# A change to a kernel

A Trainium2 kernel in raw Bass. Each change is traced through the code before it is run; then its result is given, and at the end why.

## The inputs

From the reference program:

~~~python
D_MODEL = 1024
BATCH = 1
SEQ = 256
DEPTH = 2
N_Q_HEADS = 8
N_KV_HEADS = 2
HEAD_DIM = 128
Q_GROUP = N_Q_HEADS // N_KV_HEADS
ATTN_WIDTH = N_Q_HEADS * HEAD_DIM
KV_WIDTH = N_KV_HEADS * HEAD_DIM
ROPE_AXIS_DIM = HEAD_DIM // 2
ROPE_THETA = 10000.0
GRID_W = 64
Q_BLOCK = 128
LRU_WIDTH = D_MODEL
LRU_BLOCKS = 8
LRU_BLOCK_W = LRU_WIDTH // LRU_BLOCKS
CONV_WIDTH = 4
CONV_PAD_LEFT = 2
CONV_PAD_RIGHT = 1
LRU_C = 8.0
N_BRANCHES = 2
IN_WIDTH = ATTN_WIDTH + 2 * KV_WIDTH + 2 * LRU_WIDTH + N_BRANCHES * D_MODEL
D_FF = 2816
N_EXPERTS = 8
TOP_K = 2
EXPERT_FF = 3584
N_DENSE = (DEPTH + 1) // 2
N_MOE = DEPTH // 2
N_MOD = 6
NORM_EPS = 1e-6
MEM_LEN = 256
MLA_HEADS = 6
MLA_NOPE = 64
MLA_ROPE = 32
MLA_V = 64
MLA_Q_RANK = 256
MLA_KV_RANK = 128
DIFF_HEADS = 6
DIFF_HD = 32
MOBA_HEADS = 4
MOBA_HD = 64
MOBA_BLOCK = 256
MOBA_TOPK = 3
MOBA_Q_CHUNK = 32
CROSS_HEADS = 4
CROSS_HD = D_MODEL // CROSS_HEADS
D_FF_2 = 4 * D_MODEL
EPS = 1e-6
NEG = -1e30
C_Q = MLA_Q_RANK
def setup_inputs(seed=0):
    out = dict(first_inputs(seed))
    for name, value in second_inputs(seed + 1).items():
        if name != "x":
            out[name + "_2"] = value
    return out
def setup_inputs(seed=0):
    import zlib
    import numpy as np
    out = dict(_drawn_inputs(seed))
    spreads = {}
    factors = {'q_norm_gain': 7.28,
     'k_norm_gain': 8.0,
     'lru_b_a': 8.0,
     'lru_b_x': 7.102,
     'router_b': 5.774,
     'attn_norm_2': 3.421,
     'mla_q_norm_2': 8.0,
     'mla_kv_norm_2': 8.0,
     'diff_lambda_q1_2': 3.888,
     'diff_lambda_k1_2': 8.0,
     'diff_sub_norm_2': 5.497,
     'cross_norm_2': 8.0,
     'mem_norm_2': 8.0,
     'final_norm_2': 2.878}
    for name, (base, spread) in spreads.items():
        noise = np.random.default_rng([zlib.crc32(name.encode()), seed]).standard_normal(out[name].shape)
        drawn = base * np.exp(spread * noise) if base else spread * noise
        out[name] = __import__('jax').numpy.asarray(drawn.astype(out[name].dtype))
    for name, factor in factors.items():
        out[name] = (out[name] * factor).astype(out[name].dtype)
    return out
~~~

## The kernel

This version passes the check below. Parts that the changes do not touch are left out, as marked.

~~~python
from contextlib import ExitStack
import math
import numpy as np
import concourse.bass as bass
from concourse import mybir
F32 = mybir.dt.float32
F32R = mybir.dt.float32r
I32 = mybir.dt.int32
ACT = mybir.ActivationFunctionType
ALU = mybir.AluOpType
X = mybir.AxisListType.X
P = 128
T = 256
TT = T // P
D = 1024
KD = D // P
# ... lines 17 to 24 left out
FF, EXPERTS, EFF = 2816, 8, 3584
FT, EFT = FF // P, EFF // P
TOP_K = 2
# ... lines 28 to 33 stand in the diff
MOBA_H, MOBA_HD = 4, 64
# ... lines 35 to 44 left out
SLOT = 4096
RING_A, RING_B, RING_MIX = 5, 7, 4
GROUPS = EFF // 512
TURN_AT = 4
HI_BUFFERS = 6
# ... lines 50 to 104 left out
    (name, c), half = MIX_ITEMS[n // 2], n % 2
# ... lines 106 to 118 left out
def expert_slots():
    order = []
    for g in range(GROUPS):
        order += [("gate", g), ("up", g)]
        if g:
            order.append(("down", g - 1))
    return order + [("down", GROUPS - 1)]
def expert_events():
    events, pieces = [], [(what, g, half) for what, g in expert_slots() for half in range(2)]
    for p, (what, g, half) in enumerate(pieces):
# ... lines 129 to 136 left out
def head_and_tail():
# ... lines 138 to 143 stand in the diff
    return [("ck", l, j) for j in range(4)] + [("cv", l, 0, t) for t in range(TT)]
# ... lines 145 to 166 left out
        self.value, self.who, self.nth, self.bank, self.rotation = {}, {}, {}, {}, []
# ... lines 168 to 253 left out
            self.add(memory_steps(l)[0], "acc")
# ... lines 255 to 308 left out
        for half in range(2):
# ... lines 310 to 313 left out
    def expert_part(self, events, e):
        for kind, *at in events:
            if kind == "piece":
                name, g = piece_key(*at[1:])
                self.add((name, e, g), {"moe_gate": "act", "moe_up": "dve"}.get(name, "acc"))
            elif kind == "turn":
                self.add(("moe_T", e, at[0]), "acc")
            else:
                self.add(("back", e), "acc")
# ... lines 323 to 335 left out
                self.add(memory_steps(l)[fill_at(s)[0]], "acc")
# ... lines 337 to 342 left out
        self.who[key] = who
# ... lines 344 to 419 left out
        self.first_half, self.slot, self.ready, self.before = [], [], [], []
# ... lines 421 to 447 left out
        self.at = {key: n for n, key in enumerate(self.items)}
# ... lines 449 to 452 left out
        for half in range(2):
            self.add(("mod", *key, half), ("mr", *key))
    def mix(self, name, l, c):
        for half in range(2):
# ... lines 457 to 464 left out
    grid_w, theta, half = 64, 10000.0, HD // 4
# ... lines 466 to 472 left out
    half = ROPE // 2
    f = np.float32
    return np.power(f(10000.0), -np.arange(half, dtype=f) / f(half)).astype(f).reshape(1, half)
def program(nc, I, out):
    plan, stream = Tiles(), Stream()
    with ExitStack() as ctx:
        sems = {}
        def sem(name):
            if name not in sems:
                sems[name] = ctx.enter_context(nc.semaphore(name))
            return sems[name]
# ... lines 484 to 489 left out
# ... lines 490 to 498 stand in the diff
            def cut(self, *shape):
                n = int(np.prod(shape))
                v = arena[:, self.pos:self.pos + n]
                self.pos += n
                assert self.pos <= self.end, "the arena is full"
                if len(shape) == 1:
                    return v
                names = "abcd"[:len(shape)]
                return v.rearrange(f"p ({' '.join(names)}) -> p {' '.join(names)}",
                                   **dict(zip(names, shape)))
        everything = Region(0, arena_cols)
# ... lines 510 to 512 left out
        everything.cut(2 * SLOT + HALF_LINE)
# ... lines 514 to 519 stand in the diff
        modc = everything.cut(L, 4 * KD)
        spc = everything.cut(L, 2 * KD)
        cact = everything.cut(KD)
        eps = everything.cut(1)
# ... lines 524 to 529 stand in the diff
        lam = everything.cut(8)
# ... lines 531 to 537 left out
        rows = Region(lru_at + SLOT, SLOT).cut(6, P)
# ... lines 539 to 544 left out
        gb = one.cut(2, D)
        xc_at = one.pos
# ... lines 547 to 583 left out
        blank = Region(gx_at, D).cut(D)
# ... lines 585 to 589 left out
        xn_moe = expert.cut(TT, D)
# ... lines 591 to 593 left out
        to_tokens = expert.cut(T)
        slot_index = expert.cut(P)
        y_at = expert.pos
        y_slots = expert.cut(D)
        y_hi_at = expert.pos
        weighted = Region(y_hi_at, TT * P).cut(TT, P)
        expert.cut(512)
        route_at = expert.pos
        silu_moe, hidden_moe = expert.cut(512), expert.cut(512)
        hi_at = expert.pos
        expert.cut(HI_BUFFERS * 2048 + HALF_LINE)
        y_lo = rounded("y_lo", y_at, 2, 512)
# ... lines 606 to 611 stand in the diff
        late_rest = rounded("late_rest", late_at, 2, SLOT)
# ... lines 613 to 616 left out
        rpp = Region(y_at + 2 * TT * P, 512)
        rw = rpp.cut(KD, EXPERTS)
        rb = rpp.cut(EXPERTS)
        comb = Region(small_at, 22).cut(TT, TURNS)
        place = Region(small_at + 22, 24).cut(TT, TURNS + 1)
        rsm_at = Region(small_at + 46, 114)
        lg, eq, cum, w1, w2, top = (rsm_at.cut(TT, EXPERTS) for _ in range(6))
        gap = rsm_at.cut(EXPERTS)
        more = rsm_at.cut(EXTRA).bitcast(I32)
        expert_of = rsm_at.cut(EXTRA).bitcast(I32)
# ... lines 627 to 632 stand in the diff
        of_turn_sum = rpp.cut(2 * TT + 1, EXTRA)
# ... lines 634 to 719 left out
        ready = [sem(f"slot{h // 2}_{h % 2}_landed") for h in range(2 * RING_B)]
        pe_done = sem("pe_done")
        emptied = {"act": sem("act_emptied"), "dve": sem("dve_emptied")}
        acc_emptied = sem("acc_emptied")
        def slot_mem(s):
            return ring_mem[:, s, :] if s < RING_A else late_slots[s - RING_A]
        def rest_mem(s):
            return ring_rest[:, s, :] if s < RING_A else late_rest[:, s - RING_A, :]
        def bank(key):
            return ps[:, 4 + plan.bank[key] % 4, :]
        def acc(t, c):
            return ps[:, 2 * t + c, :]
# ... lines 732 to 810 left out
        def extra_turns(eng):
            eng.wait_ge(sem("extra_turns_known"), 1)
# ... lines 813 to 820 stand in the diff
                with eng.If(extra - e > -EXPERTS):
                    turn(e)
                with eng.Else():
                    skipped(e)
# ... lines 825 to 827 left out
        def nth_at(key_of, e, back=0):
            key = key_of(1)
            n = turn_empties[plan.who[key]]
            return (plan.nth[key] - (1 + back) * n) + e * n
        def step_at(key_of, e, back=0):
# ... lines 833 to 838 stand in the diff
        per_slot = 3 * GROUPS // RING_B
        def piece_slot(p):
            what, g, half = moe_pieces[p]
            return stream.at["moe", what, 0, g]
        def piece_cols(mem, p):
            what, g, half = moe_pieces[p]
            return mem[:, half * 2048:(half + 1) * 2048]
# ... lines 846 to 891 left out
        def _(sp):
            for t in range(TT):
                sp.dma_start(x[:, t], I["x"][0, t * P:(t + 1) * P, :]).then_inc(sem(f"x_landed_{t}"), 16)
            def load(n):
                if stream.items[n][0] == "hold":
                    return
                if stream.before[n]:
                    sp.wait_ge(pe_done, max(value[stream.last_read[b]] for b in stream.before[n]))
                for dst, src in source(stream.items[n]):
                    sp.dma_start(dst, src).then_inc(ready[stream.first_half[n]], 16)
# ... lines 902 to 905 left out
            def load_turn(turn, expert, first):
                for i in range(per_turn):
# ... lines 908 to 913 left out
                            sp.wait_ge(sem("rows_scattered"), 16 * 2 * TT)
# ... lines 915 to 917 left out
                            sp.dma_start(rows_of_turn(y_rows, turn - 1), y_slots).then_inc(sem("y_stored"), 16)
# ... lines 919 to 923 left out
                    what, g = expert_slots()[i]
                    dst, src = expert_source(what, expert, g, slot_mem(s))
                    sp.dma_start(dst, src).then_inc(ready[2 * s], 16)
            def skip_turn(e):
                for n in range(stream.before_experts + per_turn - RING_B, stream.before_experts + per_turn):
                    s = stream.slot[n]
                    sp.wait_ge(ready[2 * s], (stream.ready[n] - slot_per_turn) + e * slot_per_turn)
                    sp.sem_inc(ready[2 * s], slot_per_turn)
# ... lines 932 to 939 stand in the diff
                    load_turn(e, expert_of_turn(sp, e), False)
# ... lines 941 to 952 left out
        def _(pool):
            chain = [0]
            def link(ins):
                chain[0] += 1
                ins.then_inc(sem("pool_chain"), 1)
                pool.wait_ge(sem("pool_chain"), chain[0])
            def load(dst, src, name):
                pool.dma_start(dst, src).then_inc(sem(name), 16)
# ... lines 961 to 971 left out
            for l in range(L):
# ... lines 973 to 986 left out
                if l == 0:
                    pool.wait_ge(pe_done, value["yl", 0, 3])
                    link(pool.memset(blank, 0.0))
# ... lines 990 to 995 stand in the diff
            pool.iota(slot_index.bitcast(I32), pattern=[[1, P]], base=0, channel_multiplier=0)\
                .then_inc(sem("route_constants"), 1)
            pool.memset(all_ones, 1.0).then_inc(sem("route_constants"), 1)
# ... lines 999 to 1009 stand in the diff
# ... lines 1010 to 1038 left out
        def _(pe):
# ... lines 1040 to 1481 left out
            pe.matmul(b[:, EXPERTS:2 * EXPERTS], all_ones, chosen[:, 0], start=False, stop=True)
# ... lines 1483 to 1488 stand in the diff
                pe.wait_ge(emptied[who], (plan.nth[before] - turn_empties[who]) + e * turn_empties[who])
                return bank(key_of(1))
# ... lines 1491 to 1494 left out
            def first_gather():
                for half in range(2):
                    b = open_bank(("first_gather", half))
                    for i in range(4):
                        k = 4 * half + i
                        for t in range(TT):
# ... lines 1501 to 1507 stand in the diff
# ... lines 1508 to 1538 left out
                for kind, *at in events:
                    if kind == "piece":
                        p, what, g, half = at
                        if what == "down":
# ... lines 1543 to 1550 stand in the diff
                        for m in range(4):
                            mm = pe.transpose(acc(1, 1)[:, m * P:(m + 1) * P], hidden_moe[:, m * P:(m + 1) * P], ident)
# ... lines 1553 to 1562 stand in the diff
                    for i in range(4):
# ... lines 1564 to 1571 stand in the diff
            keep_busy(acc(0, 0), 2)
            pe.wait_ge(sem("to_slots_ready"), 1)
            first_gather()
            keep_busy(acc(1, 0), 7)
# ... lines 1576 to 1582 stand in the diff
            expert_part(moe_tail, TURNS, 1)
# ... lines 1584 to 1746 left out
        def _(act):
            chain = [0]
            taken = [0]
            def link(ins):
                chain[0] += 1
                ins.then_inc(sem("act_chain"), 1)
                act.wait_ge(sem("act_chain"), chain[0])
# ... lines 1754 to 1757 left out
            def f(o, i, func, **kw):
                return act.activation(o, i, func, **kw)
# ... lines 1760 to 1860 left out
            def load(dst, src, name):
                act.dma_start(dst, src).then_inc(sem(name), 16)
# ... lines 1863 to 1901 left out
            for l in range(L):
# ... lines 1903 to 2001 left out
                        .then_inc(sem("merged_rounded"), 1)
# ... lines 2003 to 2009 stand in the diff
# ... lines 2010 to 2132 left out
            def round_last_hidden(e, half):
                if half == 0:
                    act.wait_ge(pe_done, step_at(lambda i: ("moe_T", i, GROUPS - 1), e, 1))
                else:
                    act.wait_ge(pe_done, step_at(lambda i: ("moe_down", i, GROUPS - 2), e, 1))
# ... lines 2138 to 2144 stand in the diff
                        if (what, half) == ("gate", 1):
# ... lines 2146 to 2162 stand in the diff
                round_tokens(0)
                round_weights_of(1, e)
                act.wait_ge(emptied["dve"], nth_at(lambda i: ("gather", i, 1), e))
                round_tokens(1)
                round_last_hidden(e, 0)
                round_weights_of(2, e)
# ... lines 2169 to 2175 stand in the diff
                act.sem_inc(emptied["act"], n)
                act.wait_ge(sem("hidden_moe_rounded"), e * (GROUPS + 1) - 2)
                act.sem_inc(sem("hidden_moe_rounded"), GROUPS + 1)
                act.sem_inc(sem("moe_rounded"), n_pieces)
                act.sem_inc(sem("to_tokens_ready"), 1)
# ... lines 2181 to 2186 left out
            act.wait_ge(emptied["dve"], plan.nth["first_gather", 1])
            round_tokens(1)
            for p in range(2, 5):
# ... lines 2190 to 2196 stand in the diff
                round_2(0, n)
# ... lines 2198 to 2341 left out
        def _(dve):
            chain = [0]
            taken = [0]
            def link(ins):
                chain[0] += 1
                ins.then_inc(sem("dve_chain"), 1)
                dve.wait_ge(sem("dve_chain"), chain[0])
# ... lines 2349 to 2352 left out
            def tt(o, a, b, op):
                return dve.tensor_tensor(o, a, b, op)
            def ts(o, a, s1, op0, s2=None, op1=None):
                return dve.tensor_scalar(o, a, s1, s2, op0) if op1 is None else dve.tensor_scalar(o, a, s1, s2, op0, op1)
            def stt(o, a, s, b, op0, op1):
                return dve.scalar_tensor_tensor(out=o, in0=a, scalar=s, in1=b, op0=op0, op1=op1)
# ... lines 2359 to 2730 left out
                def rest_of_hidden(j):
                    dve.wait_ge(sem("ffn_hidden_rounded"), j + 1)
                    tt(hidden_split_ffn[:, 1, j % 4], hg[:, j % 4], hidden_split_ffn[:, 0, j % 4].bitcast(F32),
                       ALU.subtract).then_inc(sem("ffn_hidden_split_ready"), 1)
# ... lines 2735 to 2800 left out
            dve.memset(to_tokens, 0.0).then_inc(sem("to_tokens_ready"), 1)
# ... lines 2802 to 2810 left out
                dve.wait_ge(sem("to_tokens_ready"), 1 + e)
                ts(to_tokens_hot[:, :], to_tokens, 0.0, ALU.is_gt).then_inc(sem("to_tokens_hot_ready"), 1)
            def find_slots(e):
                for t in range(TT):
                    ins = ts(to_slots[:, t], slot_index, place[:, t, bass.ds(e, 1)], ALU.is_equal)
                ins.then_inc(sem("to_slots_ready"), 1)
            find_slots(0)
            tokens_hot(0)
            def weigh_tokens():
                dve.wait_ge(sem("top_weights"), 1)
                for t in range(TT):
# ... lines 2822 to 2835 stand in the diff
                ts(more[0:1, 0:1], nth_crowded[0:1, EXPERTS - 1:EXPERTS], 1.0, ALU.mult)
# ... lines 2837 to 2858 stand in the diff
                for c in range(2):
                    stt(y_slots[:, c * 512:(c + 1) * 512], acc(0, c), slot_weight,
                        gb[:, 1, c * 512:(c + 1) * 512], ALU.mult, ALU.mult).then_inc(sem("y_gated"), 1)
# ... lines 2862 to 2865 left out
            def rest_of_tokens(b, gathered, e):
# ... lines 2867 to 2871 left out
                for i in range(4):
                    k = 4 + i
                    ins = ts(xg[:, k], b[:, i * P:(i + 1) * P], scale[:, k:k + 1], ALU.mult,
                             shift[:, k:k + 1], ALU.add)
# ... lines 2876 to 2884 stand in the diff
                dve.wait_ge(sem("hidden_moe_rounded"), of_turn_at(nth, GROUPS + 1, e, back))
                tt(hidden_split_moe[:, 1, a:z], acc(1, 1)[:, a:z], hidden_split_moe[:, 0, a:z].bitcast(F32),
                   ALU.subtract).then_inc(sem("hidden_moe_ready"), 1)
# ... lines 2888 to 2910 stand in the diff
                            after_third_turn()
                    else:
                        tokens_hot(e + 1)
            def expert_turn(e):
# ... lines 2915 to 2921 left out
                dve.wait_ge(sem("y_stored"), e * 16)
                gated_y(step_at(lambda i: ("moe_down", i, GROUPS - 1), e, 1))
# ... lines 2924 to 2929 stand in the diff
                dve.sem_inc(emptied["dve"], n)
                dve.sem_inc(sem("moe_rest_ready"), n_pieces)
                dve.sem_inc(sem("hidden_moe_ready"), GROUPS + 1)
# ... lines 2933 to 2940 left out
                rest_of_weights_of(p, 0)
# ... lines 2942 to 2948 stand in the diff
                    tt(x[:, t], x[:, t], xn_moe[:, t], ALU.add).then_inc(sem("y_added"), 1)
# ... lines 2950 to 2954 left out
            dve.wait_ge(sem("y_stored"), 16 * TURNS)
# ... lines 2956 to 3118 left out
                def rest_of_hidden(j):
                    dve.wait_ge(sem("hidden_rounded"), n2 * l + j + 1)
                    tt(hidden_split[:, 1, j % 4], squared[:, j % 2], hidden_split[:, 0, j % 4].bitcast(F32),
                       ALU.subtract).then_inc(sem("hidden_split_ready"), 1)
# ... lines 3123 to 3173 left out
~~~

## The check

Each version is built for the chip and then run in the instruction-level simulator with its race detector on. The run must end, and the outputs must be finite and agree with the reference within bounds. A version can fail by a data race, a semaphore race, a deadlock, NaN or inf, wrong values, a read of memory that it has not written, or a refusal by the build. The simulator fills memory that was never written with NaN and refuses most reads of bytes that still belong to an earlier tile.

## Change 1, to the kernel above

~~~diff
--- before.py
+++ after.py
@@ -28,6 +28,8 @@
 HALF_LINE = 16
 EXTRA = TOP_K * T // (P + 1)
 TURNS = EXPERTS + EXTRA
+EXT = 32
+CROWDED = 1
 MLA_H, NOPE, ROPE, MLA_V, QR, KVR = 6, 64, 32, 64, 256, 128
 QKD = NOPE + ROPE
 DIFF_H, DIFF_HD = 6, 32
@@ -138,6 +140,15 @@
     events = expert_events()
     cut = events.index(("piece", 3 * 2 * GROUPS - 5, "up", GROUPS - 1, 1)) + 1
     return events[:cut], events[cut:]
+def ext_events():
+    events = [("rows",)]
+    for p, (what, g, half) in enumerate((what, g, half) for what, g in expert_slots() for half in range(2)):
+        events.append(("piece", p, what, g, half))
+        if (what, g, half) == ("gate", 1, 0):
+            events.append(("turn", 0))
+        if what == "down" and half and g + 1 < GROUPS:
+            events.append(("turn", g + 1))
+    return events
 def piece_key(what, g, half):
     return ("moe_" + what if half else "moe_" + what + "_first", g)
 def memory_steps(l):
@@ -490,9 +501,11 @@
         def rounded(name, at, *shape):
             return nc.alloc_sbuf_tensor_at(name, [P, *shape], F32R, offset=arena_offset + 4 * at)
         ps = ctx.enter_context(nc.psum_tensor("ps", [P, 8, 512], F32))
-        slot_rows, y_rows = (nc.dram_tensor(name, (TURNS * P, D), F32).ap() for name in ("slot_rows", "y_rows"))
+        slot_rows, y_rows = (nc.dram_tensor(name, (TURNS * P + EXT, D), F32).ap() for name in ("slot_rows", "y_rows"))
         def rows_of_turn(table, e):
-            return table.rearrange("(e p) d -> e p d", p=P)[bass.ds(e, 1)].rearrange("e p d -> p (e d)")
+            return table[0:TURNS * P].rearrange("(e p) d -> e p d", p=P)[bass.ds(e, 1)].rearrange("e p d -> p (e d)")
+        def ext_rows(table):
+            return table[TURNS * P:TURNS * P + EXT]
         class Region:
             def __init__(self, start, size):
                 self.pos, self.end = start, start + size
@@ -514,6 +527,7 @@
         ident = everything.cut(P)
         rope1_at = everything.pos
         rope1 = everything.cut(2, TT, 2 * HD // 4)
+        vt1_at = everything.pos
         vt1 = everything.cut(L, V1N)
         bmT = everything.cut(L, BMN)
         vt2 = everything.cut(V2N)
@@ -524,6 +538,7 @@
         zero = everything.cut(1)
         st = everything.cut(6 * TT)
         rstd = everything.cut(TT)
+        neg_max_at = everything.pos
         neg_max = everything.cut(4, TT)
         sums = everything.cut(4, TT)
         inv_sums = everything.cut(4, TT)
@@ -606,6 +621,14 @@
         last_y_hi = rounded("last_y_hi", route_at, 2, 512)
         to_tokens_hot = rounded("to_tokens_hot", to_tokens_at, T)
         slot_weight = sums[:, 0, 0:1]
+        expert_at = Region(neg_max_at, EXPERTS).cut(EXPERTS).bitcast(I32)
+        ext_weight, ext_place = sums[:, 1, 0:1], inv_sums[:, 0]
+        rows_ext = xn_moe[0:EXT, 1]
+        xg_ext = Region(vt1_at, KD * EXT).cut(KD, EXT)
+        ext_hot = Region(y_hi_at + TT * P, TT * P).cut(TT, P)
+        ext_room = Region(xc_at + D, D)
+        ext_silu, ext_hidden, ext_turned = ext_room.cut(P), ext_room.cut(P), ext_room.cut(4, EXT)
+        y_ext = ext_room.cut(D // 4)
         weights_hi = rounded("weights_hi", hi_at + HALF_LINE, HI_BUFFERS, 2048)
         ring_rest = nc.alloc_sbuf_tensor_at("ring_rest", [P, RING_A, SLOT], F32R,
                                             offset=ring_offset)
@@ -627,6 +650,9 @@
         l2, top2, chosen = (rpp.cut(TT, EXPERTS) for _ in range(3))
         ones8, n_tokens, crowded, nth_crowded = (rpp.cut(EXPERTS) for _ in range(4))
         picked = rpp.cut(EXTRA, EXPERTS)
+        others, best, largest, cap, at_turn, moved = (rpp.cut(EXPERTS) for _ in range(6))
+        past, both, both_part = rpp.cut(TT, EXPERTS), rpp.cut(2 * TT, EXPERTS), rpp.cut(2 * TT, EXPERTS)
+        moved_sum, of_largest, gap_to = rpp.cut(1), rpp.cut(2 * TT), rpp.cut(2 * TT)
         row_of = rpp.cut(2, TT, EXPERTS)
         row_sum, row_index = rpp.cut(2 * TT), rsm_at.cut(2 * TT).bitcast(I32)
         of_turn = rpp.cut(2 * TT + 1, EXTRA, EXPERTS)
@@ -813,8 +839,11 @@
             return eng.value_load(more[0:1, 0:1], min_val=0, max_val=EXTRA)
         def expert_of_turn(eng, e):
             return eng.value_load(expert_of[0:1, bass.ds(e - EXPERTS, 1)], min_val=0, max_val=EXPERTS - 1)
-        def over_turns(eng, turn, skipped):
-            with eng.Fori(1, EXPERTS) as e:
+        def expert_at_turn(eng, e):
+            return eng.value_load(expert_at[0:1, bass.ds(e, 1)], min_val=0, max_val=EXPERTS - 1)
+        def over_turns(eng, turn, crowded_turn, skipped):
+            crowded_turn(CROWDED)
+            with eng.Fori(CROWDED + 1, EXPERTS) as e:
                 turn(e)
             extra = extra_turns(eng)
             with eng.Fori(EXPERTS, TURNS) as e:
@@ -833,6 +862,10 @@
             return (value[key_of(1)] - (1 + back) * turn_steps) + e * turn_steps
         def of_turn_at(first, per_turn, e, back=0):
             return (first - back * per_turn) + e * per_turn
+        ext_value = {event[:2]: n + 1 for n, event in enumerate(ext_events())}
+        def ext_events_of(p):
+            events, at = ext_events(), ext_value["piece", p] - 1
+            return [events[at]] + ([events[at + 1]] if events[at + 1:] and events[at + 1][0] == "turn" else [])
         moe_head, moe_tail = head_and_tail()
         moe_pieces = [at[1:] for kind, *at in moe_head + moe_tail if kind == "piece"]
         n_pieces = len(moe_pieces)
@@ -932,8 +965,10 @@
                 sp.sem_inc(sem("y_stored"), 16)
             sp.sem_inc(sem("y_stored"), 16)
             load_turn(0, 0, True)
-            with sp.Fori(1, EXPERTS) as e:
-                load_turn(e, e, False)
+            sp.wait_ge(sem("extra_turns_known"), 1)
+            load_turn(CROWDED, expert_at_turn(sp, CROWDED), False)
+            with sp.Fori(CROWDED + 1, EXPERTS) as e:
+                load_turn(e, expert_at_turn(sp, e), False)
             extra = extra_turns(sp)
             with sp.Fori(EXPERTS, TURNS) as e:
                 with sp.If(extra - e > -EXPERTS):
@@ -990,6 +1025,8 @@
                     for e in range(TURNS):
                         load(slot_rows[e * P:(e + 1) * P, :], blank, "slot_rows_blank")
                         load(y_rows[e * P:(e + 1) * P, :], blank, "slot_rows_blank")
+                    for table in (slot_rows, y_rows):
+                        load(ext_rows(table), blank[0:EXT], "slot_rows_blank")
             pool.wait_ge(sem("merged"), L)
             load(rw, I["router_w"][0].rearrange("(k p) e -> p k e", p=P), "router_landed")
             load(rb, wide(I["router_b"][0]), "router_landed")
@@ -999,11 +1036,18 @@
             pool.wait_ge(sem("route_constants"), 2)
             pool.affine_select(out=before_me, in_=all_ones, compare_op=ALU.is_gt, fill=0.0, base=0,
                                pattern=[[1, P]], channel_multiplier=-1).then_inc(sem("route_constants"), 1)
-            pool.wait_ge(sem("slot_rows_blank"), 32 * TURNS)
+            pool.wait_ge(sem("slot_rows_blank"), 32 * (TURNS + 1))
             pool.wait_ge(sem("row_index_ready"), 1)
             for n in range(2 * TT):
                 pool.indirect_dma_start(slot_rows, bass.IndirectOffsetOnAxis(row_index[:, n:n + 1], 0),
                                         xn_moe[:, n % TT], None).then_inc(sem("rows_scattered"), 16)
+            pool.wait_ge(sem("rows_scattered"), 16 * 2 * TT)
+            load(rows_ext, ext_rows(slot_rows), "ext_rows_landed")
+            pool.wait_ge(sem("ext_y_ready"), 4)
+            for j in range(4):
+                pool.dma_start(ext_rows(y_rows)[:, j * D // 4:(j + 1) * D // 4], y_ext[EXT * j:EXT * j + EXT])\
+                    .then_inc(sem("ext_y_stored"), 16)
+            pool.wait_ge(sem("ext_y_stored"), 64)
             pool.wait_ge(sem("y_stored"), 16 * TURNS)
             for n in range(2 * TT):
                 if n == TT:
@@ -1483,6 +1527,8 @@
             pe.matmul(b[:, 2 * EXPERTS:3 * EXPERTS], all_ones, chosen[:, 0], start=True, stop=False)
             done(pe.matmul(b[:, 2 * EXPERTS:3 * EXPERTS], all_ones, chosen[:, 1], start=False, stop=True))
             base_acc = acc_uses[0]
+            def up_bank(g, ext):
+                return bank(("moe_up", 0, g)) if not ext or g == GROUPS - 1 else bank(("gather", 1, 1))
             def open_at(key_of, e):
                 before = plan.rotation[plan.bank[key_of(1)] - 4]
                 who = plan.who[before]
@@ -1501,7 +1547,70 @@
                             mm = pe.matmul(b[:, i * P:(i + 1) * P], xn_moe[:, t, k * P:(k + 1) * P],
                                            to_slots[:, t], start=(t == 0), stop=(t == 1))
                     done(mm)
-            def expert_part(events, e, back=0):
+            def gate_bank(g, ext):
+                return bank(("moe_gate", 0, g)) if not ext or g == GROUPS - 1 else bank(("gather", 1, 0))
+            def open_crowded(what, g):
+                b = gate_bank(g, True) if what == "gate" else up_bank(g, True)
+                if g < GROUPS - 1:
+                    who = "act" if what == "gate" else "dve"
+                    before = (lambda i: ("moe_" + what, i, g - 1)) if g else \
+                        (lambda i: ("gather", i, 0 if what == "gate" else 1))
+                    pe.wait_ge(emptied[who], nth_at(before, CROWDED))
+                return b
+            ext_gate, ext_up, ext_out = bank(("moe_gate", 0, 0)), bank(("moe_up", 0, 0)), acc(1, 0)
+            def ext_gather():
+                pe.wait_ge(emptied["dve"], nth_at(lambda i: ("moe_up", i, GROUPS - 1), CROWDED - 1))
+                pe.wait_ge(sem("ext_rows_landed"), 16)
+                for k in range(KD):
+                    pe.transpose(ext_up[:, k * EXT:(k + 1) * EXT], rows_ext[:, k * P:(k + 1) * P], ident[0:EXT, 0:EXT])
+                pe.wait_ge(sem("ext_hot_ready"), 1)
+                for t in range(TT):
+                    mm = pe.matmul(ext_up[:, KD * EXT:KD * EXT + 1], ext_hot[:, t], comb[:, t, CROWDED:CROWDED + 1],
+                                   start=(t == 0), stop=(t == TT - 1))
+                mm.then_inc(sem("ext_done"), 1)
+            def ext_step(kind, *at):
+                if kind == "turn":
+                    pe.wait_ge(sem("ext_hidden_ready"), at[0] + 1)
+                    pe.transpose(ext_up[:, P:2 * P], ext_hidden, ident).then_inc(sem("ext_done"), 1)
+                    return
+                p, what, g, half = at
+                n = piece_slot(p)
+                if half == 0:
+                    pe.wait_ge(ready[2 * stream.slot[n]], stream.ready[n] + CROWDED * (16 * per_slot))
+                raw = piece_cols(slot_mem(stream.slot[n]), p)
+                if what == "down":
+                    if half == 0:
+                        pe.wait_ge(sem("ext_hidden_turned"), g + 1)
+                        if g == 0:
+                            pe.wait_ge(sem("to_tokens_ready"), 1 + CROWDED)
+                    w = raw.rearrange("p (m n) -> p m n", m=2)
+                    for m in range(2):
+                        for j in range(4):
+                            mm = pe.matmul(ext_out[EXT * j:EXT * j + EXT, 0:D // 4], ext_turned[:, 2 * half + m],
+                                           w[:, m, j * D // 4:(j + 1) * D // 4],
+                                           start=(g == 0 and half == 0 and m == 0),
+                                           stop=(g == GROUPS - 1 and half == 1 and m == 1))
+                    mm.then_inc(sem("ext_done"), 1)
+                    return
+                w = raw.rearrange("p (k n) -> p k n", k=KD // 2)
+                if half == 0:
+                    if what == "gate" and g == 0:
+                        pe.wait_ge(sem("xg_ext_ready"), 1)
+                        pe.wait_ge(emptied["act"], nth_at(lambda i: ("moe_gate", i, GROUPS - 1), CROWDED - 1))
+                    elif what == "gate":
+                        pe.wait_ge(sem("ext_silu_ready"), g)
+                        if g == GROUPS - 1:
+                            pe.wait_ge(sem("to_tokens_ready"), 2 + CROWDED)
+                    elif g:
+                        pe.wait_ge(sem("ext_hidden_turned"), g)
+                b = ext_gate if what == "gate" else ext_up
+                for i in range(KD // 2):
+                    k = half * KD // 2 + i
+                    for j in range(4):
+                        mm = pe.matmul(b[EXT * j:EXT * j + EXT, 0:P], xg_ext[:, k], w[:, i, j * P:(j + 1) * P],
+                                       start=(k == 0), stop=(k == KD - 1))
+                mm.then_inc(sem("ext_done"), 1)
+            def expert_part(events, e, back=0, ext=False):
                 def project(b, p, g):
                     pe.wait_ge(sem("moe_rest_ready"), (p + 1) + e * n_pieces)
                     if p < 2:
@@ -1543,8 +1652,11 @@
                             down(p, g)
                         else:
                             if half == 0:
-                                b = open_at(lambda i: ("moe_" + what, i, g), e)
+                                b = open_crowded(what, g) if ext else open_at(lambda i: ("moe_" + what, i, g), e)
                             project(b, p, g)
+                        if ext and p + HI_BUFFERS < n_pieces:
+                            for event in ext_events_of(p + HI_BUFFERS):
+                                ext_step(*event)
                     elif kind == "turn":
                         g = at[0]
                         pe.wait_ge(emptied["dve"], nth_at(lambda i: ("moe_up", i, g), e, back))
@@ -1553,10 +1665,11 @@
                         done(mm)
                     else:
                         pe.wait_ge(sem("weighted_ready"), 1 + e)
+                        b = ext_gate if ext else acc(1, 0)
                         for t in range(TT):
-                            mm = pe.transpose(acc(1, 0)[:, t * P:(t + 1) * P], weighted[:, t], ident)
+                            mm = pe.transpose(b[:, t * P:(t + 1) * P], weighted[:, t], ident)
                         done(mm)
-            def expert_turn(e):
+            def gather(e):
                 pe.wait_ge(sem("slot_rows_landed"), 16 * e)
                 for half in range(2):
                     b = open_at(lambda i: ("gather", i, half), e)
@@ -1564,8 +1677,22 @@
                         k = 4 * half + i
                         mm = pe.transpose(b[:, i * P:(i + 1) * P], rows_moe[:, k * P:(k + 1) * P], ident)
                     done(mm)
+            def expert_turn(e):
+                gather(e)
                 expert_part(moe_tail, e, 1)
                 expert_part(moe_head, e)
+            def crowded_turn(e):
+                gather(e)
+                pieces = [n for n, event in enumerate(moe_tail) if event[0] == "piece"]
+                expert_part(moe_tail[:pieces[1]], e, 1)
+                ext_gather()
+                for i, n in enumerate(pieces[1:]):
+                    expert_part(moe_tail[n:(pieces + [len(moe_tail)])[i + 2]], e, 1)
+                    for p in (2 * i, 2 * i + 1):
+                        for event in ext_events_of(p):
+                            ext_step(*event)
+                expert_part(moe_head, e, ext=True)
+                pe.wait_ge(sem("ext_y_ready"), 4)
             def skipped(e):
                 pe.wait_ge(pe_done, (value["moe_up", 0, GROUPS - 1] - turn_steps) + e * turn_steps)
                 pe.sem_inc(pe_done, turn_steps)
@@ -1576,7 +1703,7 @@
             for j in range(4):
                 wait_emptied(pe, plan.rotation[plan.bank["first_gather", 0] + 1 - j])
             expert_part(moe_head, 0)
-            over_turns(pe, expert_turn, skipped)
+            over_turns(pe, expert_turn, crowded_turn, skipped)
             keep_busy(open_bank(("last_scatter", 0)), 7)
             pe.wait_ge(pe_done, value["moe_up", TURNS - 1, GROUPS - 1])
             pe.sem_inc(pe_done, 2)
@@ -2003,7 +2130,7 @@
                 g0, sg0, ya0, yl0 = (MIX_AT[name, 0] for name in ("gx", "sg", "ya", "yl"))
                 round_piece(g0 + 3)
                 if l:
-                    act.wait_ge(sem("slot_rows_blank"), 32 * TURNS)
+                    act.wait_ge(sem("slot_rows_blank"), 32 * (TURNS + 1))
                 gelu(0)
                 gelu(1)
                 modulation(l, 5)
@@ -2138,7 +2265,19 @@
                     act.wait_ge(sem("hidden_moe_ready"), of_turn_at(GROUPS, GROUPS + 1, e, 1))
                 f(hidden_split_moe[:, 0, half * 256:half * 256 + 256], acc(1, 1)[:, half * 256:half * 256 + 256],
                   ACT.Copy).then_inc(sem("hidden_moe_rounded"), 1)
-            def expert_head(e):
+            def gate_bank(g, ext):
+                return bank(("moe_gate", 0, g)) if not ext or g == GROUPS - 1 else bank(("gather", 1, 0))
+            ext_gate, ext_up = bank(("moe_gate", 0, 0)), bank(("moe_up", 0, 0))
+            def ext_step(p):
+                for event in ext_events_of(p):
+                    if event[0] == "turn":
+                        act.wait_ge(sem("ext_done"), ext_value[event])
+                        f(ext_turned, ext_up[:, P:2 * P], ACT.Copy).then_inc(sem("ext_hidden_turned"), 1)
+                    elif event[2] == "gate" and event[4]:
+                        act.wait_ge(sem("ext_done"), ext_value[event[:2]])
+                        act.wait_ge(sem("ext_hidden_ready"), event[3])
+                        f(ext_silu, ext_gate[:, 0:P], ACT.Silu).then_inc(sem("ext_silu_ready"), 1)
+            def expert_head(e, ext=False):
                 for kind, *at in moe_head:
                     if kind == "piece":
                         p, what, g, half = at
@@ -2146,17 +2285,21 @@
                             act.wait_ge(pe_done, step_at(lambda i: ("moe_gate", i, g), e))
                             if g:
                                 act.wait_ge(emptied["dve"], nth_at(lambda i: ("moe_up", i, g - 1), e))
-                            f(silu_moe, bank(("moe_gate", 0, g)), ACT.Silu).then_inc(emptied["act"], 1)
+                            f(silu_moe, gate_bank(g, ext), ACT.Silu).then_inc(emptied["act"], 1)
                         if p + HI_BUFFERS < n_pieces:
                             round_weights_of(p + HI_BUFFERS, e)
+                            if ext:
+                                ext_step(p + HI_BUFFERS)
                     elif kind == "turn":
                         act.wait_ge(pe_done, step_at(lambda i: ("moe_T", i, at[0]), e))
                         f(hidden_split_moe[:, 0, :], acc(1, 1), ACT.Copy).then_inc(sem("hidden_moe_rounded"), 1)
                     else:
                         act.wait_ge(pe_done, step_at(lambda i: ("back", i), e))
-                        f(to_tokens, acc(1, 0)[:, 0:T], ACT.Copy, accum_out=slot_weight)\
+                        f(to_tokens, (ext_gate if ext else acc(1, 0))[:, 0:T], ACT.Copy, accum_out=slot_weight)\
                             .then_inc(sem("to_tokens_ready"), 1)
-            def expert_turn(e):
+            def crowded_turn(e):
+                expert_turn(e, True)
+            def expert_turn(e, ext=False):
                 round_weights_of(0, e)
                 evict_tokens(bank(("gather", 1, 0)), step_at(lambda i: ("gather", i, 0), e))
                 act.wait_ge(emptied["act"], nth_at(lambda i: ("gather", i, 0), e))
@@ -2169,7 +2312,11 @@
                 round_last_hidden(e, 1)
                 for p in range(3, HI_BUFFERS):
                     round_weights_of(p, e)
-                expert_head(e)
+                    if ext and p == 3:
+                        ext_step(1)
+                if ext:
+                    ext_step(4)
+                expert_head(e, ext)
             def skipped(e):
                 n = turn_empties["act"]
                 act.wait_ge(emptied["act"], (plan.nth["moe_gate", 0, GROUPS - 1] - n) + e * n)
@@ -2190,7 +2337,7 @@
                 round_weights_of(p, 0)
             round_weights_of(5, 0)
             expert_head(0)
-            over_turns(act, expert_turn, skipped)
+            over_turns(act, expert_turn, crowded_turn, skipped)
             for half in range(2):
                 round_last_hidden(TURNS, half)
             for n in range(2):
@@ -2822,14 +2969,30 @@
                     link(ts(w2[:, t], w2[:, t], gap[:, 4 + t:5 + t], ALU.mult))
                     link(stt(comb[:, t, 0:EXPERTS], w1[:, t], gap[:, 6 + t:7 + t], w2[:, t], ALU.mult, ALU.add))
             def rest_of_routing():
-                link(ts(crowded, n_tokens, float(P), ALU.is_gt))
+                link(dve.tensor_copy(others, n_tokens))
+                link(dve.memset(others[:, 0:1], -1.0))
+                link(dve.max(best, others))
+                link(ts(eq[:, 0], others, best[:, 0:1], ALU.is_equal))
+                link(dve.tensor_tensor_scan(moved, ones8, eq[:, 0], 0.0, ALU.mult, ALU.add))
+                link(ts(moved, moved, 1.0, ALU.is_equal))
+                link(tt(largest, eq[:, 0], moved, ALU.mult))
+                ts(cap, largest, float(EXT), ALU.mult, float(P), ALU.add)
+                link(ts(moved, slot_index[:, 0:EXPERTS], -1.0, ALU.mult, float(CROWDED), ALU.add))
+                link(tt(moved, moved, largest, ALU.mult))
+                dve.tensor_reduce(moved_sum, moved, X, ALU.add)
+                link(tt(at_turn, slot_index[:, 0:EXPERTS], moved, ALU.add))
+                link(tt(at_turn[:, CROWDED:CROWDED + 1], at_turn[:, CROWDED:CROWDED + 1], moved_sum, ALU.subtract))
+                ts(expert_at[0:1], at_turn[0:1], 1.0, ALU.mult)
+                in_both = lambda v: v.unsqueeze(1).to_broadcast([P, TT, EXPERTS])
+                link(tt(crowded, n_tokens, cap, ALU.is_gt))
+                link(tt(past, cum, in_both(cap), ALU.subtract))
                 link(dve.tensor_tensor_scan(nth_crowded, ones8, crowded, 0.0, ALU.mult, ALU.add))
                 for i in range(EXTRA):
                     ins = stt(picked[:, i], nth_crowded, float(i + 1), crowded, ALU.is_equal, ALU.mult)
                 link(ins)
                 one_row = lambda v: v.unsqueeze(1).to_broadcast([P, EXTRA, EXPERTS])
                 for t in range(TT):
-                    tt(of_turn[:, t], picked, one_row(cum[:, t]), ALU.mult)
+                    tt(of_turn[:, t], picked, one_row(past[:, t]), ALU.mult)
                     tt(of_turn[:, TT + t], picked, one_row(comb[:, t, 0:EXPERTS]), ALU.mult)
                 link(tt(of_turn[:, 2 * TT], picked, one_row(slot_index[:, 0:EXPERTS]), ALU.mult))
                 link(dve.tensor_reduce(of_turn_sum, of_turn, X, ALU.add))
@@ -2837,22 +3000,49 @@
                 ts(expert_of[0:1], of_turn_sum[0:1, 2 * TT], 1.0, ALU.mult).then_inc(sem("extra_turns_known"), 1)
                 for t in range(TT):
                     dve.tensor_copy(comb[:, t, EXPERTS:TURNS], of_turn_sum[:, TT + t])
-                    ins = ts(place[:, t, EXPERTS:TURNS], of_turn_sum[:, t], float(P + 1), ALU.subtract)
+                    ins = ts(place[:, t, EXPERTS:TURNS], of_turn_sum[:, t], 1.0, ALU.subtract)
                 link(ins)
                 here, after = row_of[:, 0], row_of[:, 1]
-                link(ts(crowded, nth_crowded, float(P), ALU.mult, float(P * (EXPERTS - 2)), ALU.add))
-                link(stt(crowded, slot_index[:, 0:EXPERTS], -float(P), crowded, ALU.mult, ALU.add))
+                link(ts(at_turn, at_turn, float(P), ALU.mult))
+                link(ts(moved, at_turn, -1.0, ALU.mult, float(P * (TURNS - 1)), ALU.add))
+                link(ts(crowded, nth_crowded, float(P), ALU.mult, float(P * (EXPERTS - 1 - TURNS + 1)), ALU.add))
+                link(tt(crowded, crowded, cap, ALU.subtract))
                 link(ts(here, place[:, :, 0:EXPERTS], float(P), ALU.is_ge))
-                link(tt(here, here, crowded.unsqueeze(1).to_broadcast([P, TT, EXPERTS]), ALU.mult))
+                link(tt(here, here, in_both(moved), ALU.mult))
+                link(ts(past, past, 0.0, ALU.is_gt))
+                link(tt(past, past, in_both(crowded), ALU.mult))
+                link(tt(here, here, past, ALU.add))
                 link(tt(here, here, place[:, :, 0:EXPERTS], ALU.add))
-                link(stt(here, slot_index[:, 0:EXPERTS].unsqueeze(1).to_broadcast([P, TT, EXPERTS]), float(P), here,
-                         ALU.mult, ALU.add))
+                link(tt(here, here, in_both(at_turn), ALU.add))
                 link(tt(l2, chosen, w1, ALU.subtract))
                 link(tt(after, here, l2, ALU.mult))
                 link(tt(here, here, w1, ALU.mult))
                 link(dve.tensor_reduce(row_sum, row_of.rearrange("p c t e -> p (c t) e"), X, ALU.add))
                 ts(row_index, row_sum, 1.0, ALU.mult).then_inc(sem("row_index_ready"), 1)
                 dve.wait_ge(sem("row_index_ready"), 1)
+                dve.tensor_copy(both[:, 0:TT], place[:, :, 0:EXPERTS])
+                link(dve.tensor_copy(both[:, TT:2 * TT], comb[:, :, 0:EXPERTS]))
+                in_all = lambda v: v.unsqueeze(1).to_broadcast([P, 2 * TT, EXPERTS])
+                link(tt(both_part, both, in_all(largest), ALU.mult))
+                link(dve.tensor_reduce(of_largest, both_part, X, ALU.add))
+                link(tt(gap_to, both[:, :, CROWDED], of_largest, ALU.subtract))
+                for i in range(2 * TT):
+                    ins = ts(both_part[:, i], largest, gap_to[:, i:i + 1], ALU.mult)
+                link(ins)
+                link(tt(both, both, both_part, ALU.add))
+                dve.tensor_copy(place[:, :, 0:EXPERTS], both[:, 0:TT])
+                link(dve.tensor_copy(comb[:, :, 0:EXPERTS], both[:, TT:2 * TT]))
+                for t in range(TT):
+                    dve.tensor_copy(place[:, t, CROWDED:CROWDED + 1], of_largest[:, t:t + 1])
+                    dve.tensor_copy(comb[:, t, CROWDED:CROWDED + 1], of_largest[:, TT + t:TT + t + 1])
+                    ins = ts(ext_place[:, t:t + 1], of_largest[:, t:t + 1], float(P), ALU.subtract)
+                link(ins)
+                for t in range(TT):
+                    ins = ts(ext_hot[:, t].rearrange("p (j n) -> p j n", j=4),
+                             slot_index[:, 0:EXT].unsqueeze(1).to_broadcast([P, 4, EXT]),
+                             ext_place[:, t:t + 1], ALU.is_equal)
+                ins.then_inc(sem("ext_hot_ready"), 1)
+                find_slots(CROWDED)
             scale, shift = modc[:, 1, 3 * KD:4 * KD], modc[:, 1, 2 * KD:3 * KD]
             def gated_y(before):
                 dve.wait_ge(pe_done, before)
@@ -2876,9 +3066,29 @@
                 ins.then_inc(emptied["dve"], 1)
                 rest(0)
                 rest(1)
-            def rest_of_weights_of(p, e):
+            def up_bank(g, ext):
+                return bank(("moe_up", 0, g)) if not ext or g == GROUPS - 1 else bank(("gather", 1, 1))
+            ext_up, ext_out = bank(("moe_up", 0, 0)), acc(1, 0)
+            def ext_tokens():
+                dve.wait_ge(sem("ext_done"), ext_value[("rows",)])
+                for k in range(KD):
+                    ts(xg_ext[:, k], ext_up[:, k * EXT:(k + 1) * EXT], scale[:, k:k + 1], ALU.mult,
+                       shift[:, k:k + 1], ALU.add)
+                dve.tensor_copy(ext_weight, ext_up[:, KD * EXT:KD * EXT + 1]).then_inc(sem("xg_ext_ready"), 1)
+            def ext_product(g):
+                dve.wait_ge(sem("ext_silu_ready"), g + 1)
+                tt(ext_hidden, ext_silu, ext_up[:, 0:P], ALU.mult).then_inc(sem("ext_hidden_ready"), 1)
+            def ext_outputs():
+                dve.wait_ge(sem("xg_ext_ready"), 1)
+                for j in range(4):
+                    a, z = EXT * j, EXT * j + EXT
+                    stt(y_ext[a:z], ext_out[a:z, 0:D // 4], ext_weight[a:z], gb[a:z, 1, j * D // 4:(j + 1) * D // 4],
+                        ALU.mult, ALU.mult).then_inc(sem("ext_y_ready"), 1)
+            def rest_of_weights_of(p, e, ext=False):
                 s = stream.slot[piece_slot(p)]
                 dve.wait_ge(sem("moe_rounded"), (p + 1) + e * n_pieces)
+                if ext:
+                    dve.wait_ge(sem("ext_done"), ext_value["piece", p])
                 tt(piece_cols(rest_mem(s), p), piece_cols(slot_mem(s), p),
                    weights_hi[:, p % HI_BUFFERS].bitcast(F32), ALU.subtract).then_inc(sem("moe_rest_ready"), 1)
             def rest_of_hidden(nth, a, z, e, back=0):
@@ -2888,23 +3098,28 @@
             def outputs_taken(e):
                 dve.wait_ge(sem("y_gated"), 2 * e)
                 dve.sem_inc(acc_emptied, 1)
-            def expert_head(e, after_third_turn=None):
+            def expert_head(e, after_third_turn=None, ext=False):
                 for kind, *at in moe_head:
                     if kind == "piece":
                         p, what, g, half = at
                         if (what, half) == ("up", 1):
                             dve.wait_ge(pe_done, step_at(lambda i: ("moe_up", i, g), e))
                             dve.wait_ge(emptied["act"], nth_at(lambda i: ("moe_gate", i, g), e))
-                            tt(hidden_moe, silu_moe, bank(("moe_up", 0, g)), ALU.mult).then_inc(emptied["dve"], 1)
+                            tt(hidden_moe, silu_moe, up_bank(g, ext), ALU.mult).then_inc(emptied["dve"], 1)
                             if g == TURN_AT - 2:
                                 dve.wait_ge(sem("to_slots_ready"), 1 + e)
                                 for t in range(TT):
                                     ins = ts(weighted[:, t], to_slots[:, t], comb[:, t, bass.ds(e, 1)], ALU.mult)
                                 ins.then_inc(sem("weighted_ready"), 1)
                                 dve.wait_ge(sem("weighted_ready"), 1 + e)
-                                find_slots(e + 1)
+                                if not after_third_turn:
+                                    find_slots(e + 1)
                         if p + HI_BUFFERS - 1 < n_pieces:
-                            rest_of_weights_of(p + HI_BUFFERS - 1, e)
+                            rest_of_weights_of(p + HI_BUFFERS - 1, e, ext)
+                            if ext and moe_pieces[p + HI_BUFFERS - 1][0] == "up" and moe_pieces[p + HI_BUFFERS - 1][2]:
+                                ext_product(moe_pieces[p + HI_BUFFERS - 1][1])
+                            if ext and p + HI_BUFFERS == n_pieces:
+                                ext_outputs()
                     elif kind == "turn":
                         rest_of_hidden(at[0] + 1, 0, 512, e)
                         if at[0] == 2 and after_third_turn:
@@ -2924,6 +3139,20 @@
                 rest_of_weights_of(4, e)
                 outputs_taken(e)
                 expert_head(e)
+            def crowded_turn(e):
+                rest_of_tokens(bank(("gather", 1, 1)), step_at(lambda i: ("gather", i, 1), e), e)
+                rest_of_hidden(GROUPS, 0, 256, e, 1)
+                ext_tokens()
+                rest_of_weights_of(0, e, True)
+                rest_of_hidden(GROUPS + 1, 256, 512, e, 1)
+                for p in range(1, 4):
+                    rest_of_weights_of(p, e, True)
+                ext_product(0)
+                dve.wait_ge(sem("y_stored"), e * 16)
+                gated_y(step_at(lambda i: ("moe_down", i, GROUPS - 1), e, 1))
+                rest_of_weights_of(4, e, True)
+                outputs_taken(e)
+                expert_head(e, ext=True)
             def skipped(e):
                 n = turn_empties["dve"]
                 dve.wait_ge(emptied["dve"], (plan.nth["moe_up", 0, GROUPS - 1] - n) + e * n)
@@ -2942,7 +3171,7 @@
             dve.sem_inc(acc_emptied, 1)
             rest_of_weights_of(4, 0)
             expert_head(0, rest_of_routing)
-            over_turns(dve, expert_turn, skipped)
+            over_turns(dve, expert_turn, crowded_turn, skipped)
             def add_stored():
                 dve.wait_ge(sem("y_back"), 16 * 2 * TT)
                 for t in range(TT):
~~~

### Trace

1. Hunks in order.
- Constants `EXT=32`, `CROWDED=1`; `ext_events`.
- 32 more rows in `slot_rows` and `y_rows`.
- Aliases: `expert_at` on `neg_max`, `xg_ext` from `vt1_at`, `ext_hot` in the y_hi room, `ext_room` at `xc_at + D`, `rows_ext` in `xn_moe[0:32,1]`, and nine lines' worth of `rpp` cuts.
- `over_turns` peels turn 1.
- SP takes the expert of a turn from `expert_at`.
- Pool blanks, loads and stores the extension rows.
- PE gets `ext_gather`, `ext_step`, `open_crowded`, and a moved back transpose.
- ACT gets the extension silu and the turned copy.
- DVE gets new routing, `ext_tokens`, `ext_product`, `ext_outputs`.

2. Does `rpp` still fit in 512? Cuts: 64+8=72; three of 16 give 120; four of 8 give 152; `picked` 24 gives 176; six of 8 give 224; `past`, `both`, `both_part` 80 give 304; 1+4+4 give 313; `row_of` 32 gives 345; `row_sum` 4 gives 349; `of_turn` 120 gives 469; `of_turn_sum` 15 gives 484. It fits. `rsm_at`: 96+8+3+3+4 = 114, exact. `ext_room`: 128+128+128+256 = 640 of 1024. `expert_at` needs 8 columns and `neg_max` has 4*2.

3. Is the swap right? `others[:,0]` is -1, so expert 0 is never chosen; the scan keeps the first of tied maxima. For largest L, `moved[L]=1-L`, so `at_turn[L]=1`, and `at_turn[1]` becomes 1+moved[1]-(1-L) = L. With L=1 everything stays. The swap is its own inverse, so the same values serve as `expert_at`. `moved_sum` is followed by a linked instruction on the same engine before it is read, as are the other unlinked writes.

4. Row numbers. Token p of L with 128 <= p < 160: 128*(TURNS-1) + p = 128*11 + (p-128), the extension rows. A token beyond cap: 128*(TURNS-1) + p + 128*nth + 128*(EXPERTS-TURNS) - cap = 128*(EXPERTS-1+nth) + p-cap, the extra turn. Others with p >= 128 have cap 128 and past >= 1, so the same sum holds. Extra-turn place is `cum-cap-1` = p-cap. An unused extra turn gets place -1, which meets no slot. The earlier subtraction of P+1 moved into cap plus 1. `place` and `comb` columns are exchanged only after `row_index_ready`; turn 0 reads column 0 alone.

5. Could `find_slots` be lost? It is skipped in `expert_head(0, ...)` and called as `find_slots(CROWDED)` at the end of `rest_of_routing`. The count of `to_slots_ready` is still 2 before turn 1's wait for 1+e = 2.

6. Pool and DRAM. Blank loads: 22+2 = 24, times 16 = 384 = 32*(TURNS+1); both waits agree. `rows_ext` overwrites `xn_moe` after all four scatters completed (64), and `row_index_ready` follows DVE's use of the first gather. The y gather into `xn_moe` comes after `ext_y_ready` 4, thus after PE read `rows_ext`. Stores are awaited at 64. SP waits `extra_turns_known` before reading `expert_at`, which DVE wrote earlier; turn 0's loads do not depend on that wait.

7. Do raw weights survive until the extension reads them? `ring_rest` lies on `ring_offset`, so the rest is written in place. With `ext`, DVE waits `ext_done >= ext_value["piece", p]` first, and SP's reuse follows the main matmul, which follows the rest. Closed. PE's order is rows, 0,1 / 2,3 / 4,turn 0,5, then piece p+6 after main piece p, last 41 after main 35. That equals `ext_events`, one increment each.

8. Deadlock? Main pieces: gate g 6g-2, up g 6g, down g 6g+8. Start: PE does 38, `ext_gather`, 39, ext 0,1; DVE does `ext_tokens`, rest 0, second hidden half, rest 1; PE 40, ext 2,3; DVE rest 2,3, `ext_product(0)` after ACT's `ext_step(1)` (after rounding 3, whose buffer piece 39 freed). PE 41, ext 4, turn 0; ACT's `ext_step(4)` after rounding 5. No cycle. Middle, g=3: PE turn 3 follows ext 21 at main 15; DVE product 3 follows rest 19 at main 14; silu 3 is at ACT main 11. Last: turn 6 after ext 39 at main 33, product 6 at DVE main 32; `ext_outputs` at DVE main 36 after ext 41. All producers precede their waiters.

9. PSUM banks. With a four-bank rotation gate 0, 2, 4, 6 share a bank, and up likewise; groups 0..5 move to the gather banks. gate g waits for the emptying of gate g-1, up g for up g-1. `ext_gate` is rewritten after `ext_silu_ready` g, `ext_up` after `ext_hidden_turned` g. Turn g writes `ext_up` only after the product read it. Main gate 6 and up 6 open without a wait: silu 6 is ordered by turn 6's `ext_hidden_ready` 7, and the last turned copy by ext down 6 (main 34) before main 36. Turn 2's gathers reuse banks last emptied by gate 5 and up 5, as the rotation already says.

10. Extension maths. Outputs at partitions 32j are legal column tiles. Each quadrant has its own start; the Trainium skill's PSUM page says `first_mm` clears the bank only on the written quadrants. Hidden [32j+s, n] transposes to [n, j, s], which matches chunk 2*half+m. The weight column starts a group at column 256 after the transposes; only bits clear, data stays. `ext_out` is first used after `to_tokens_ready` 2, and turn 2 cannot touch it before `ext_y_ready` 4.

11. Is the back transpose into `ext_gate` ordered? It waits only `weighted_ready`. ext gate 6 waits `to_tokens_ready` 3 (memset, turn 0, turn 1), which covers the reader afterwards. Before it, ACT's silu 5 must be done: turn 5's wait at main 27 gives that. So back has to sit between main 27 and 28; the event's place is in left-out lines, and nothing printed contradicts it.

12. Remaining: `ext_turned` is [P,4,32] against a source of [P,128]; counts agree, and the Trainium skill does not say that shapes must match. The extent of `vt1`/`bmT` under the 256 columns of `xg_ext`, and who else uses `ext_room`, are left out.

13. Weighing: routing, counts and event order all close. The riskiest access is the back transpose into `ext_gate`, closed afterwards by `pe.wait_ge(sem("to_tokens_ready"), 2 + CROWDED)`; its earlier side rests on unseen placement. No printed line gives a failure, so a pass is expected; a data race is the likeliest alternative.

Verdict before the run: it passes the check (chance of passing: 73 in 100).

### Result

The version deadlocked.

~~~text
DeadlockException: Deadlock detected!
simulate(): machine quiescent with 9 timeline(s) still parked — deadlock:
  Core 0: ACT waits for PE, PE waits for DVE, DVE waits for ACT.
  The program has branches, so an instruction said to be still to come may never run.
  Core 0: ACT is stuck at I-16662 (Activation, kernel.py:1886): ext_done (Sem172) is 12 and must be >= 13. PE I-7377 (Matmult, kernel.py:1574) would add 1, but PE is stuck at it; 37 more instructions would add to it.
  Core 0: PE is stuck at I-7377 (Matmult, kernel.py:1574): ext_hidden_ready (Sem175) is 1 and must be >= 2. DVE I-20228 (TensorTensor, kernel.py:2501) would add 1, but DVE is stuck at it; 5 more instructions would add to it.
  Core 0: DVE is stuck at I-20228 (TensorTensor, kernel.py:2501): ext_silu_ready (Sem174) is 1 and must be >= 2. ACT I-16673 (Activation, kernel.py:1886) would add 1, but comes 7 instructions after I-16662, where ACT is stuck; 4 more instructions would add to it.
  Core 0: PL is stuck at I-1139 (DMACopy, kernel.py:1048): ext_y_ready (Sem142) is 0 and must be >= 4. DVE I-20380 (TensorScalarPtr, kernel.py:2505) would add 1, but comes 97 instructions after I-20228, where DVE is stuck; 3 more instructions would add to it.
  Core 0: SP is stuck at I-456 (DMACopy, kernel.py:959): pe_done (Sem114) is 352 and must be >= 354. PE I-7391 (Mat
~~~

## Trying a fix

ACT waits for `ext_done` 13, which is `("turn", 1)`. PE holds it at 12, before that turn's transpose, because `ext_hidden_ready` is 1 and must be 2. DVE holds the product for `ext_silu_ready` 2, and it is 1. The SP line is cut. Silu 1 belongs to piece 5, `("gate", 1, 1)`. ACT's `expert_turn` calls `ext_step(1)` and `ext_step(4)`, and `expert_head` starts at `p + HI_BUFFERS` = 6, so no call takes piece 5. ACT goes on to the turned copy at piece 9, before silu 2. The message fits: I-16673 plus four more are silus 2 to 6. The line set wrong is the lone `ext_step(4)`. ACT must take piece 5 after turn 0's copy and before the head. PE and DVE already cover pieces 0 to 41.

~~~diff
--- before.py
+++ after.py
@@ -2317,4 +2317,5 @@
                 if ext:
                     ext_step(4)
+                    ext_step(5)
                 expert_head(e, ext)
             def skipped(e):
~~~

`ext_step(5)` waits for `ext_done` 8, which PE reaches in its tail loop, and `ext_hidden_ready` 1, which precedes turn 0. PE needs nothing later from ACT there, so no new cycle arises. Silus then number seven, so product 1 and turn 1 proceed, and gate 2 no longer opens early. The first fault hid everything after main piece 3: the unprinted place of `back` against extension gate 6, and the aliases, remain the main risk. Chance of passing: 82 in 100.

The patched version passed the check.

The run confirms that turn 1 completes with silu 1 restored; the patched version was not run on a chip. The patch cures the fault and gives up no part of the change. "no longer opens early" is false: extension gate 2's wait for `ext_silu_ready` 2 could never have been met. "must take piece 5 after turn 0's copy and before the head" is too strong: before `ext_step(4)`, or at the start of `expert_head`, would also serve.

## Why change 1 failed

The deciding rule is semaphore arithmetic in the code: each wait needs an increment that its producer can issue before it meets a wait that depends on that same increment. The kernel before the change had neither the extension steps nor their semaphores, so these waits and the missing increment came with the change. A chip would be harmed too: the Trainium skill's page on debugging hangs lists an unsatisfiable set of semaphore waits as a cause.

The trace in hindsight. Step 8 went wrong. It listed "ACT's `ext_step(4)` after rounding 5. No cycle", jumped to g=3, and concluded "All producers precede their waiters". It assumed that ACT visits every piece with a silu. Step 7 had enumerated PE's order against `ext_events`, but no step did so for ACT. Trying `ext_product(1)` would have shown the count short by one. Step 13's claim that event order closes rests on the same gap, and its "No printed line gives a failure" is false: the printed calls of ACT's `ext_step` leave out piece 5.

Step 8 also gives down g as 6g+8. That holds for g up to 5. The last down is at 40, since there are 42 pieces. Its forms 6g-2 for gate and 6g for up hold only from g = 1: gate 0 is at 0 and up 0 at 2. Step 1 is also off in its "nine lines' worth of `rpp` cuts": the diff adds twelve cuts on three lines. Neither slip bears on the deadlock. The patched version keeps the back transpose that step 11 questioned, so its placement did not fail in the simulator.

To carry over. When one event list is walked by several engines and an engine calls its steps partly by hand and partly in a loop with an offset, list the indices each engine actually visits, especially at the seam, and count each semaphore's increments against its waits.
